# A change to a kernel

A Trainium2 kernel in Tile for eight cores. Each change is traced through the code before it is run; then its result is given, and at the end why.

## The inputs

From the reference program:

~~~python
D_MODEL = 1024
BATCH = 1
SEQ = 512
DEPTH = 1
FOX_HEADS = 8
FOX_HEAD_DIM = D_MODEL // 16
GLA_HEADS = 4
GLA_HEAD_K = D_MODEL // 16
GLA_HEAD_V = D_MODEL // 8
GLA_GATE_RANK = 16
GLA_GATE_TAU = 16.0
GLA_CHUNK = 64
Q_BLOCK = 128
FOX_W = FOX_HEADS * FOX_HEAD_DIM
GLA_KW = GLA_HEADS * GLA_HEAD_K
GLA_VW = GLA_HEADS * GLA_HEAD_V
D_MIX = FOX_W + GLA_VW
IN_SPLITS = (FOX_W, FOX_W, FOX_W, FOX_HEADS, GLA_KW, GLA_KW, GLA_VW, GLA_VW, GLA_GATE_RANK)
D_IN = FOX_W * 3 + FOX_HEADS + GLA_KW * 2 + GLA_VW * 2 + GLA_GATE_RANK
N_MEM = 256
MEM_HEADS = 4
MEM_HEAD_DIM = D_MODEL // MEM_HEADS
D_FF = 2816
MACARON_W = 0.5
RMS_EPS = 1e-6
kernel_name = "fox_gla_hymba_macaron_sandwich_layer"
_drawn_inputs = setup_float32
def setup_float32(seed: int = 0) -> dict:
    key = jax.random.key(0)
    ks = jax.random.split(key, 24)
    L = DEPTH
    return {
        "x": jax.random.normal(ks[0], (BATCH, SEQ, D_MODEL), jnp.float32),
        "mem": jax.random.normal(ks[1], (BATCH, N_MEM, D_MODEL), jnp.float32),
        "ffn1_g_pre": _gain(ks[2], (L, D_MODEL)),
        "ffn1_w_gu": _normal(ks[3], (L, D_MODEL, 2 * D_FF), D_MODEL ** -0.5),
        "ffn1_w_down": _normal(ks[4], (L, D_FF, D_MODEL), D_FF ** -0.5),
        "ffn1_g_post": _gain(ks[5], (L, D_MODEL)),
        "mix_g_pre": _gain(ks[6], (L, D_MODEL)),
        "mix_w_in": _normal(ks[7], (L, D_MODEL, D_IN), D_MODEL ** -0.5),
        "mix_w_a2": _normal(ks[8], (L, GLA_GATE_RANK, GLA_KW), GLA_GATE_RANK ** -0.5),
        "mix_b_a": _normal(ks[9], (L, GLA_KW), 0.1),
        "mix_b_f": _normal(ks[10], (L, FOX_HEADS), 0.1),
        "mix_g_gla": _gain(ks[11], (L, GLA_VW)),
        "mix_w_out": _normal(ks[12], (L, D_MIX, D_MODEL), D_MIX ** -0.5),
        "mix_g_post": _gain(ks[13], (L, D_MODEL)),
        "mem_g_pre": _gain(ks[14], (L, D_MODEL)),
        "mem_g_kv": _gain(ks[15], (L, D_MODEL)),
        "mem_w_q": _normal(ks[16], (L, D_MODEL, D_MODEL), D_MODEL ** -0.5),
        "mem_w_kv": _normal(ks[17], (L, D_MODEL, 2 * D_MODEL), D_MODEL ** -0.5),
        "mem_w_o": _normal(ks[18], (L, D_MODEL, D_MODEL), D_MODEL ** -0.5),
        "mem_g_post": _gain(ks[19], (L, D_MODEL)),
        "ffn2_g_pre": _gain(ks[20], (L, D_MODEL)),
        "ffn2_w_gu": _normal(ks[21], (L, D_MODEL, 2 * D_FF), D_MODEL ** -0.5),
        "ffn2_w_down": _normal(ks[22], (L, D_FF, D_MODEL), D_FF ** -0.5),
        "ffn2_g_post": _gain(ks[23], (L, D_MODEL)),
    }
def setup_float32(seed=0):
    import zlib
    import numpy as np
    out = dict(_drawn_inputs(seed))
    spreads = {}
    factors = {'ffn1_g_pre': 3.118,
     'ffn1_g_post': 4.366,
     'mix_b_a': 2.702,
     'mix_b_f': 4.321,
     'mix_g_gla': 5.984,
     'mix_g_post': 3.968,
     'mem_g_pre': 5.087,
     'mem_g_kv': 3.385,
     'mem_g_post': 17.116,
     'ffn2_g_pre': 31.357,
     'ffn2_g_post': 45.922}
    for name, (base, spread) in spreads.items():
        noise = np.random.default_rng([zlib.crc32(name.encode()), seed]).standard_normal(out[name].shape)
        drawn = base * np.exp(spread * noise) if base else spread * noise
        out[name] = __import__('jax').numpy.asarray(drawn.astype(out[name].dtype))
    for name, factor in factors.items():
        out[name] = (out[name] * factor).astype(out[name].dtype)
    return out
def setup_inputs():
    return {k: jnp.asarray(v).astype(jnp.bfloat16) for k, v in setup_float32(0).items()}
~~~

## The kernel

This version passes the check below. Parts that the changes do not touch are left out, as marked.

~~~python
import numpy as np
import ml_dtypes
from concourse import mybir, bass
BF = mybir.dt.bfloat16
F32 = mybir.dt.float32
F16 = mybir.dt.float16
F32R = mybir.dt.float32r
ACT = mybir.ActivationFunctionType
ALU = mybir.AluOpType
EPS = 1e-6
G8 = [list(range(8))]
C4 = ("core_a", "core_b")
C8 = ("core_a", "core_b", "hbm")
def input_shard_spec():
    return {
        "x": (None, C8, None),
        "mix_w_a2": (None, None, C4),
        "mix_b_a": (None, C4),
        "mix_b_f": (None, C8),
        "mix_g_gla": (None, C8),
    }
def consts():
    i = np.arange(128)
    cmask = np.where(i[None, :] > i[:, None], 1e30, 0.0).astype(ml_dtypes.bfloat16)
    same = (i[:, None] // 64) == (i[None, :] // 64)
    gmask = np.where(same & (i[:, None] <= i[None, :]), 1.0, 0.0).astype(ml_dtypes.bfloat16)
    pair = ((i[:, None] % 64) == (i[None, :] % 64)).astype(np.float32) / 1024.0
    return np.eye(128).astype(np.float16), np.concatenate([cmask, gmask], axis=1), pair
def kernel(tc, ins, outs):
    nc = tc.nc
    with (
        tc.sbuf_pool(name="sb", bufs=1) as sb,
        tc.psum_pool(name="ps", bufs=1) as ps,
        tc.manual_schedule(engines={mybir.EngineType.PE, mybir.EngineType.SP, mybir.EngineType.DVE, mybir.EngineType.Activation, mybir.EngineType.Pool}),
    ):
        build(tc, nc, ins, outs, sb, ps)
def build(tc, nc, ins, outs, sb, ps):
    V, S, P, T, SP = nc.vector, nc.scalar, nc.gpsimd, nc.tensor, nc.sync
    lo, hi = slice(0, 64), slice(64, 128)
    uid = [0]
    def nm(s):
        uid[0] += 1
        return f"{s}_{uid[0]}"
    def tl(shape, dt, name, tag=None):
        return sb.tile(shape, dt, name=name, tag=tag or name)
    def psb(b, shape=None, dt=F32):
        return ps.tile(shape or [128, 512], dt, name=nm("p"), tag=f"b{b}")
    def after(inst, dep):
        tc.add_manual_dep(inst.ins, dep.ins.name, mybir.DependencyInfo(mybir.DependencyClass.Sync, mybir.DependencyReason.DATA), reason="pace")
    hr = [tl([128, 8, 64], F16, f"hr{t}") for t in range(3)]
    ur = [tl([128, 8, 2, 64], F16, f"ur{j}") for j in range(4)]
    yr = [tl([128, 8, 256], F16, f"yr{j}") for j in range(2)]
    orc = tl([128, 8, 64], F16, "orc")
    kr = tl([128, 8, 256], F16, "kr")
    vr = tl([128, 8, 256], F16, "vr")
    rr = tl([128, 8, 64], F16, "rr")
    rs = [tl([128, 8, 2, 64], F16, f"rs{j}") for j in range(2)]
    gater = tl([128, 8, 64], F16, "gater")
    id_np, msk_np, pair_np = consts()
    id_d = nc.inline_tensor(id_np, name="idc")
# ... lines 61 to 68 left out
    sgn = tl([128, 1], F32, "sgn")
    V.memset(sgn[lo, :], -0.125)
    V.memset(sgn[hi, :], 0.125)
    mhalf = tl([128, 2], F32, "mhalf")
# ... lines 73 to 75 left out
    def preload(func):
        S.activation(warm[:], warm[:], func)
    def ln_exp():
        S.preload_act_table_set("natural_log_exp_and_others")
    eps1 = tl([128, 1], F32, "eps1")
# ... lines 81 to 85 left out
    def heat(n, b):
        d = psb(b)
        for _ in range(n):
            T.matmul(d[:], lhsT=zer[:, 0:128], rhs=zer[:], start=True, stop=True)
# ... lines 90 to 92 left out
    S.dma_start(out=xown[lo, :], in_=x_d[:, 0:512])
    P.dma_start(out=xown[hi, :], in_=x_d[:, 512:1024])
    S.dma_start(out=pairt[:].bitcast(F32), in_=pair_d[:])
    ln_exp()
    P.dma_start(out=id16t[:], in_=id_d[:])
    g1row = tl([8, 128], BF, "g1row")
    P.dma_start(out=g1row[:], in_=ins["ffn1_g_pre"][0].rearrange("(k p) -> k p", p=128))
# ... lines 100 to 103 left out
    def load_gu(name):
        w = tl([128, 2, 8, 352], BF, name, "gu")
        src = ins[name][0].rearrange("(k p) (g n) -> p g k n", p=128, g=2)
        return w, [(lambda g=g, k=k: SP.dma_start(out=w[:, g, k::4], in_=src[:, g, k::4, bass.ds(pid * 352, 352)])) for k in range(4) for g in range(2)]
    def load_down(name, t):
        src = ins[name][0].rearrange("(R h) (e n) -> h R e n", R=8, e=2)
        m = 128 if t < 2 else 96
        w = tl([128, 8, 2, 256], BF, f"{name}{t}", f"dn{t}")
        return w, [(lambda a=a, e=e: SP.dma_start(out=w[0:m, a:a + 4, e], in_=src[t * 128:t * 128 + m, a:a + 4, e, 0:256])) for a in range(0, 8, 4) for e in range(2)]
    def load_down_own(name):
        w = tl([128, 3, 2, 256], BF, name + "o", "dno")
        for t in range(3):
            m = 128 if t < 2 else 96
            src = ins[name][0][bass.ds(pid * 352 + t * 128, m), :].rearrange("p (e n) -> p e n", e=2)
            SP.dma_start(out=w[0:m, t], in_=src[:, :, 256:512])
        return w
    def load_gain_bc(name, tag):
        g = tl([128, 512], BF, name, tag)
        for h in range(2):
            SP.dma_start(out=g[h * 64:(h + 1) * 64, :], in_=ins[name][0:1, h * 512:(h + 1) * 512].broadcast_to([64, 512]))
        return g
    dn1, dn1_go = zip(*(load_down("ffn1_w_down", t) for t in range(3)))
    dn1_go = [g for t in dn1_go for g in t]
# ... lines 127 to 131 left out
    win_s = ins["mix_w_in"][0].rearrange("(k p) n -> p k n", p=128)
    wa = tl([128, 8, 128], BF, "wa")
    wb = tl([128, 8, 128], BF, "wb")
    wv = tl([128, 8, 128], BF, "wv")
    wz = tl([128, 8, 1], BF, "wz")
    wga = tl([128, 8, 16], BF, "wga")
    wd = tl([128, 8, 128], BF, "wd")
    wa2 = tl([16, 64], BF, "wa2")
    bfa = tl([128, 1], BF, "bfa")
    ones = tl([128, 128], F16, "ones")
    at = tl([128, 4, 128], F16, "at")
    vz = tl([128, 4, 2, 64], F16, "vz")
    reset = tl([128, 512], F32, "reset")
    def gains(rows, n, name, b):
        gps = psb(b, [128, n], F32)
        T.matmul(gps[:], lhsT=rows[:], rhs=id16[0:n, 0:n], start=True, stop=True)
        g = tl([128, n], F32, name)
        V.tensor_copy(g[:], gps[:])
        return g
    def rsqrt(ssq, scale, eps, parts=slice(0, 128), w=1, tag=""):
        v = tl([128, w], F32, nm("rv"), f"rv{w}{tag}")
        r = tl([128, w], F32, nm("rr"), f"rr{w}{tag}")
        V.tensor_scalar(out=v[parts, :], in0=ssq, scalar1=scale, scalar2=eps, op0=ALU.mult, op1=ALU.add)
        P.tensor_tensor(out=r[parts, :], in0=v[parts, :], in1=mhalf[parts, 0:w], op=ALU.pow)
        return r
    g1T = tl([128, 8], F32, "g1T")
    st0 = tl([128, 2], F32R, "st0")
    sq0 = tl([128, 512], BF, "sq0", "junk")
    S.activation(sq0[:, 0:256], xown[:, 0:256], ACT.Square, accum_out=st0[:].bitcast(F32)[:, 0:1])
    V.tensor_tensor_reduce(out=sq0[:, 256:512], in0=xown[:, 256:512], in1=xown[:, 256:512], scale=1.0, scalar=0.0, op0=ALU.mult, op1=ALU.add, accum_out=st0[:].bitcast(F32)[:, 1:2])
    with tc.collective(
        replica_groups=G8,
        shared_outs=[t[:] for t in hr] + [u[:] for u in ur + yr] + [orc[:], kr[:], vr[:], rr[:], gater[:]] + [t[:] for t in rs],
        sems=29,
    ) as cc:
        sem = iter(cc.sems)
        def send(dst, src, **kw):
            s = next(sem)
            inc = cc.remote_dma_broadcast_einops(dst, src, remote_sem=s, **kw)
            cc.wait_inc(s, inc, acquire=[dst])
        KS = [0, 4, 1, 5, 2, 6, 3, 7]
        slot = {k: s for s, k in enumerate(KS)}
        def urv(k):
            s = slot[k]
            return ur[s // 2][:, :, s % 2, :]
        def ffn_gu(gu, dno, rs=None, first=lambda: None, hook=lambda: None):
            marks = []
            hss = []
            rf = None if rs is None else rs[:].rearrange("p s k -> p (s k)")
            rf2 = tl([64, 256], F16, nm("rf2"), "rf2")
            def silu(dst, src, f, m, n, tag="qd"):
                if rs is not None:
                    ga = tl([128, n], F32, nm("ga"), tag)
                    V.tensor_tensor(out=ga[0:m, 0:n], in0=src, in1=f, op=ALU.mult)
                    src = ga[0:m, 0:n]
                S.activation(dst, src, ACT.Silu)
            def times(dst, up, gated):
                return V.scalar_tensor_tensor(out=dst, in0=up, scalar=1.0 / 64, in1=gated, op0=ALU.mult, op1=ALU.mult)
            for t in range(2):
                pgu = [psb(2 * t), psb(2 * t + 1)]
                for ka, kb in [(0, 2), (2, 4), (4, 6), (6, 8)] if t == 0 else [(0, 8)]:
                    mms = []
                    for g in range(2):
                        for j, k in list(enumerate(KS))[ka:kb]:
                            mm = T.matmul(pgu[g][:], lhsT=gu[:, g, k, t * 128:t * 128 + 128], rhs=urv(k), start=(j == 0), stop=(j == 7))
                        mms.append(mm)
                    if t == ka == 0:
                        first()
                if t == 0 and rs is not None:
                    P.tensor_copy(rf2[0:32, :], rf[0:32, 0:256])
                    P.tensor_copy(rf2[32:64, :], rf[32:64, 256:512])
                sg = tl([128, 512], F32, nm("sg"), "sg")
                hs = tl([128, 8, 64], F16, nm("hs"), f"hs{t}")
                silu(sg[:], pgu[0][:], rf if rs is not None else None, 128, 512)
                hw = times(hs[:].rearrange("p s k -> p (s k)"), pgu[1][:], sg[:])
                send(hr[t][:], hs[:], rearrange="R p S k -> S p R k")
                marks.append((mms[0], mms[1], hw))
                hss.append(hs)
            hook()
            hs = tl([128, 8, 64], F16, nm("hs"), "hs2")
            hf = hs[:].rearrange("p s k -> p (s k)")
            sg = tl([128, 512], F32, nm("sg"), "sg")
            sg2 = tl([128, 256], F32, nm("sg2"), "kd")
            pa, pb = psb(4), psb(5, [128, 256])
            for j, k in enumerate(KS):
                for g in range(2):
                    mm = T.matmul(pa[g * 64:g * 64 + 64, :], lhsT=gu[:, g, k, 256:320], rhs=urv(k), start=(j == 0), stop=(j == 7))
            for j, k in enumerate(KS):
                for g in range(2):
                    for e in range(2):
                        q = g * 64 + e * 32
                        mm2 = T.matmul(pb[q:q + 32, :], lhsT=gu[:, g, k, 320:352], rhs=urv(k)[:, 4 * e:4 * e + 4, :], start=(j == 0), stop=(j == 7))
            silu(sg[hi, :], pa[lo, :], rf[lo, :] if rs is not None else None, 64, 512)
            silu(sg2[hi, :], pb[lo, :], rf2[:] if rs is not None else None, 64, 256, "sp2")
            times(hf[lo, :], pa[hi, :], sg[hi, :])
            for e in range(2):
                q = slice(64 + e * 32, 96 + e * 32)
                hw = times(hf[64:96, e * 256:e * 256 + 256], pb[q, :], sg2[q, :])
            send(hr[2][0:96], hs[0:96], rearrange="R p S k -> S p R k")
            marks.append((mm, mm2, hw))
            hss.append(hs)
            return marks, ffn_part(dno, hss)
        def own_mm(f, ops, mid={}, tail=4):
            def mm(n, c):
                lhsT, w = ops[n]
                k = min(256, w.shape[2] - c * 256)
                for h in range(2):
                    T.matmul(f[c][h * 64:(h + 1) * 64, 0:k], lhsT=lhsT, rhs=w[:, h, c * 256:c * 256 + k], start=(n == 0), stop=(n == len(ops) - 1))
# ... lines 240 to 250 left out
            def part(t, j):
                m = 128 if t < 2 else 96
                for e in range(2):
                    T.matmul(pp[j][e][:], lhsT=w[0:m, t, e, j * 128:j * 128 + 128], rhs=hs[t][0:m].rearrange("p s k -> p (s k)"), start=(t == 0), stop=(t == 2))
            def end():
                last = []
                for j in range(2):
                    part(2, j)
                for j in range(2):
                    pst = tl([128, 8, 2, 64], F16, nm("pst"), f"pst{j}")
                    for e in range(2):
                        last.append((S.copy if e == 0 else V.tensor_copy)(pst[:, :, e, :], pp[j][e][:].rearrange("p (s k) -> p s k", s=8)))
                    send(rs[j][:].rearrange("p s e k -> p s (e k)"), pst[:].rearrange("p s e k -> p s (e k)"), rearrange="R p S k -> S p R k")
                return last
# ... lines 265 to 285 left out
        def total(b, cols, w):
            tot = psb(b, [128, w])
            for i, c in enumerate(cols):
                T.matmul(tot[:], lhsT=pair, rhs=c, start=(i == 0), stop=(i == len(cols) - 1))
            return tot
        def power(src, eps, name, scale=1.0):
            v = tl([128, 1], F32, nm(name), name + "v")
            r = tl([128, 1], F32, nm(name), name)
            S.activation(v[:], src, ACT.Ln, bias=eps[:], scale=scale)
            S.activation(r[:], v[:], ACT.Exp, scale=-0.5)
            return r
        def turn_send(h, r2, g, banks, gather):
            dr = tl([128, 128], F16, nm("dr"), "dr0")
            V.tensor_scalar(out=dr[:], in0=id16, scalar1=r2[:], scalar2=None, op0=ALU.mult)
            uT = tl([128, 8, 64], F16, nm("uT"), "uT")
            pts = []
            for c in range(4):
                pt = psb(banks[c], [128, 2, 64])
                T.matmul(pt[:].rearrange("p h t -> p (h t)"), lhsT=h[:, c * 128:(c + 1) * 128], rhs=dr[:], start=True, stop=True)
                pts.append(pt)
            first = last = None
            for c in range(4):
                last = V.tensor_tensor(
                    out=uT[:, 2 * c:2 * c + 2, :],
                    in0=pts[c][:],
                    in1=g.rearrange("p (h c) -> p c h", h=2)[:, c, :].unsqueeze(2).broadcast_to([128, 2, 64]),
                    op=ALU.mult,
                )
                first = first or last
                if gather:
                    send(ur[c][:].rearrange("p r k t -> p r (k t)"), uT[:, 2 * c:2 * c + 2, :].rearrange("p k t -> p (k t)"), repeat="R p f -> S p R f")
            return first
        def post(f, res, ms, gpost, ff, g, tag, banks, gather, late, fills):
            st = tl([128, 6], F32R, nm("st"), "st")
            sf = [st[:].bitcast(F32)[:, i:i + 1] for i in (0, 1, 2, 4, 3, 5)]
            fg = tl([128, 512], F16, nm("fg"), "ptmp")
            j1 = tl([128, 512], BF, nm("junk"), "junk")
            j2 = tl([128, 512], BF, nm("junk"), "junk2")
            o = [slice(0, 256), slice(256, 512)]
            for c in range(2):
                S.activation(j1[:, o[c]], f[c][:], ACT.Square, scale=2.0 if ff else 1.0, accum_out=sf[c])
            def product(c):
                V.tensor_tensor(out=fg[:, o[c]], in0=f[c][:], in1=gpost[:, o[c]], op=ALU.mult)
            def cross(c):
                V.tensor_tensor_reduce(out=j2[:, o[c]], in0=fg[:, o[c]], in1=res[:, o[c]], scale=2.0, scalar=0.0, op0=ALU.mult, op1=ALU.add, accum_out=sf[4 + c])
            def square(c):
                S.activation(j1[:, o[c]], fg[:, o[c]], ACT.Square, accum_out=sf[2 + c])
            dr = tl([128, 128], F16, nm("dr"), "dr0")
            dr2 = tl([128, 128], F16, nm("dr"), "dr1")
            h = tl([128, 512], F16, nm("h"), tag)
            uT = tl([128, 8, 64], F16, nm("uT"), "uT")
            product(0)
            if late:
                cross(0)
                product(1)
            else:
                product(1)
                cross(0)
# ... lines 344 to 356 left out
            pts = {}
            def turn(src, d, cs, **kw):
                for c in cs:
                    if c not in pts:
                        pts[c] = psb(banks[2 + c], [128, 2, 64])
                    T.matmul(pts[c][:].rearrange("p h t -> p (h t)"), lhsT=src[:, c * 128:(c + 1) * 128], rhs=d, **kw)
# ... lines 363 to 368 left out
            def sums():
                tot2.append(psb(banks[1], [128, 2]))
                for c in range(2):
                    T.matmul(tot2[0][:], lhsT=pair, rhs=st[:, 2 + 2 * c:4 + 2 * c], start=(c == 0), stop=(c == 1))
            def power2():
                V.tensor_copy(s2[:], tot2[0][:])
                V.tensor_scalar(out=q1[:], in0=s2[:, 0:1], scalar1=r[:], scalar2=s2[:, 1:2], op0=ALU.mult, op1=ALU.add)
                S.activation(r2v[:], q1[:], ACT.Ln, bias=ms[:], scale=r[:])
                S.activation(r2[:], r2v[:], ACT.Exp, scale=-0.5)
            def make_h():
                V.scalar_tensor_tensor(out=h[:], in0=fg[:], scalar=r[:], in1=res[:], op0=ALU.mult, op1=ALU.add)
            if late:
                turn(res, id16, range(2), start=True, stop=False)
                fills[1]()
                turn(res, id16, range(2, 4), start=True, stop=False)
                turn(fg, dr[:], range(4), start=False, stop=True)
                sums()
                fills[2]()
            else:
                fills[1]()
                sums()
# ... lines 390 to 392 left out
                fills[2]()
                turn(h, dr2[:], range(4), start=True, stop=True)
            fills[3]()
            last = None
            for c in range(4):
                if not gather and c == 2:
                    for e in range(2):
                        S.activation(uT[:, 2 * c + e, :], pts[c][:, e, :], ACT.Copy, scale=g[:, 4 * e + c:4 * e + c + 1])
                    power2()
                else:
                    evac = V.tensor_tensor(
                        out=uT[:, 2 * c:2 * c + 2, :],
                        in0=pts[c][:],
                        in1=g.rearrange("p (h c) -> p c h", h=2)[:, c, :].unsqueeze(2).broadcast_to([128, 2, 64]),
                        op=ALU.mult,
                    )
                if gather:
                    last = evac if c == 0 or not late else last
                    send(ur[c][:].rearrange("p r k t -> p r (k t)"), uT[:, 2 * c:2 * c + 2, :].rearrange("p k t -> p (k t)"), repeat="R p f -> S p R f")
                    if late and c == 0:
                        power2()
            if late:
                V.tensor_scalar(out=dr2[:, 0:64], in0=id16[:, 0:64], scalar1=r2[:], scalar2=late, op0=ALU.mult, op1=ALU.mult)
                make_h()
            V.tensor_scalar(out=q2[:], in0=q1[:], scalar1=r[:], scalar2=ms[:], op0=ALU.mult, op1=ALU.add)
            fills[4]()
            return h, q2, uT, last, dr2[:, 0:64]
        def spread(dr, b):
            pd = psb(b, [128, 64])
            T.matmul(pd[:], lhsT=ones[:], rhs=dr, start=True, stop=True)
            ro = tl([128, 64], F16, nm("ro"), "ro")
            return ro, S.copy(ro[:], pd[:])
        wgaT = tl([16, 8, 128], BF, "wgaT", "tb")
        nbfa = tl([128, 1], F32, "nbfa")
        gtps = []
        def fold():
            for j in range(2):
                gtps.append(psb(2 + j, [16, 4, 128]))
                for k in range(4):
                    T.matmul(gtps[j][:, k, :], lhsT=wga[:, 4 * j + k, :], rhs=id16, start=True, stop=True)
        def fold_end():
            for j in range(2):
                S.copy(wgaT[:, 4 * j:4 * j + 4, :], gtps[j][:])
            gep = psb(6, [128, 8, 64])
            for k in range(8):
                T.matmul(gep[:, k, :], lhsT=wgaT[:, k, :], rhs=wa2[:], start=True, stop=True)
            S.copy(wd[:, :, 0:64], wz[:].broadcast_to([128, 8, 64]))
            S.copy(wd[:, :, 64:128], gep[:])
            preload(ACT.Softplus)
        gT = tl([128, 32], F32, "gT")
        g16 = tl([128, 32], F32, "g16")
        def all_gains():
            gps = psb(7, [128, 32])
            T.matmul(gps[:], lhsT=gain_rows[:], rhs=id16[0:32, 0:32], start=True, stop=True)
            V.tensor_copy(gT[:], gps[:])
            V.tensor_scalar(out=g16[:], in0=gps[:], scalar1=1.0 / 16, scalar2=None, op0=ALU.mult)
        tot0 = total(0, [st0[:, 0:1], st0[:, 1:2]], 1)
        heat(2, 6)
        gps = psb(1, [128, 8])
        T.matmul(gps[:], lhsT=g1row[:], rhs=id16[0:8, 0:8], start=True, stop=True)
        rx = power(tot0[:], eps1, "r1")
        preload(ACT.Silu)
        V.tensor_copy(g1T[:], gps[:])
        msx = tl([128, 1], F32, "msx")
        V.tensor_scalar(out=msx[:], in0=tot0[:], scalar1=EPS, scalar2=None, op0=ALU.add)
        heat(1, 6)
        sent0 = turn_send(xown, rx, g1T[:], [2, 3, 4, 5], True)
        heat(5, 6)
        P.dma_start(out=wa2[:], in_=ins["mix_w_a2"][0])
        P.dma_start(out=bfa[lo, :], in_=ins["mix_b_f"][0:1, 0:1].broadcast_to([64, 1]))
        P.dma_start(out=bfa[hi, :], in_=ins["mix_b_a"][0].rearrange("(p o) -> p o", o=1))
        for j, n in enumerate(gnames):
            P.dma_start(out=gain_rows[j * 8:(j + 1) * 8, :], in_=ins[n][0].rearrange("(k p) -> k p", p=128))
        for p in (lo, hi):
            P.dma_start(out=glag[p, :], in_=ins["mix_g_gla"][0].rearrange("(p o) -> p o", o=1))
        P.memset(ones[:], 1.0)
        P.memset(at[:], 0.0)
        P.memset(vz[:], 0.0)
        P.memset(reset[:], 1.0)
        P.memset(reset[hi, :].rearrange("p (c t) -> p c t", c=8)[:, :, 0:1], 0.0)
        after(gu1_go[7](), sent0)
        dn1_go[0]()
        dn1_go[1]()
        dno1 = load_down_own("ffn1_w_down")
        for go in dn1_go[2:5]:
            go()
        marks, part1 = ffn_gu(gu1, dno1, hook=all_gains)
        gp_ffn1 = tl([128, 512], BF, "ffn1_g_post", "gpa")
        after(dn1_go[5](), marks[0][2])
        dn1_go[6]()
        after(dn1_go[7](), marks[1][2])
        for go in dn1_go[8:12]:
            go()
        ln_exp()
        f1, sums1 = ffn_down(dn1, part1)
        for h in range(2):
            SP.dma_start(out=gp_ffn1[h * 64:(h + 1) * 64, :], in_=ins["ffn1_g_post"][0:1, h * 512:(h + 1) * 512].broadcast_to([64, 512]))
        SP.dma_start(out=wga[:], in_=win_s[:, :, 3080:3096])
        SP.dma_start(out=wz[:], in_=win_s[:, :, bass.ds(pid + 1536, 1)])
        for i, (dst, off) in enumerate((
            (wb[:, :, 0:64], pid * 64 + 512), (wb[:, :, 64:128], head * 64 + 1800),
            (wa[:, :, 0:64], pid * 64), (wa[:, :, 64:128], head * 64 + 1544),
        )):
            ld = SP.dma_start(out=dst, in_=win_s[:, :, bass.ds(off, 64)])
            if i == 1:
                after(ld, sums1[-1])
        mt_ = [tl([128, 1024], BF, f"mt{i}", ["mt0", "mt1"][i]) for i in range(2)]
        for i in range(2):
# ... lines 501 to 503 left out
        def mem_turn_in():
            for b in range(4):
                mps.append(psb([5, 0, 7, 6][b], [128, 2, 256]))
                for kk in range(2):
                    for i in range(2):
                        T.matmul(mps[b][:, kk, i * 128:(i + 1) * 128], lhsT=mt_[i][:, (b * 2 + kk) * 128:(b * 2 + kk + 1) * 128], rhs=id16, start=True, stop=True)
# ... lines 510 to 513 left out
        P.tensor_scalar(out=nbfa[:], in0=bfa[:], scalar1=-1.0, scalar2=None, op0=ALU.mult)
# ... lines 515 to 523 left out
        rmem = rsqrt(ssq[:], 1.0 / 1024, EPS, w=2)
        wgr = tl([128, 8, 64], BF, "wgr")
        wkv = tl([128, 8, 256], BF, "wkv")
        wkv_s = ins["mem_w_kv"][0].rearrange("(k p) (g n) -> p k g n", p=128, g=2)
        SP.dma_start(out=msk[:], in_=msk_d[:])
        for dst, off in ((wv[:, :, 0:64], pid * 64 + 1024), (wv[:, :, 64:128], pid * 64 + 2056)):
            SP.dma_start(out=dst, in_=win_s[:, :, bass.ds(off, 64)])
        after(SP.dma_start(out=wgr[:], in_=win_s[:, :, bass.ds(pid * 64 + 2568, 64)]), sent1)
        for g in range(2):
            SP.dma_start(out=wkv[:, :, g * 128:(g + 1) * 128], in_=wkv_s[:, :, g, bass.ds(pid * 128, 128)])
        wout = tl([128, 8, 1024], BF, "wout", "wo")
        src = ins["mix_w_out"][0].rearrange("(g R p) n -> g p R n", g=2, p=64)
        for r in range(0, 8, 4):
            for g in range(2):
                SP.dma_start(out=wout[g * 64:(g + 1) * 64, r:r + 4, :], in_=src[g, :, r:r + 4, :])
        gp_mix = load_gain_bc("mix_g_post", "gpb")
        pz, pa, pb = psb(1), psb(2), psb(3)
        pv = psb(4, [128, 4, 128])
        for w, pp, ka, kb in (
            (wd, pz, 0, 2), (wb, pb, 0, 1), (wd, pz, 2, 4), (wb, pb, 1, 2), (wd, pz, 4, 6), (wb, pb, 2, 3),
            (wd, pz, 6, 8), (wb, pb, 3, 8), (wa, pa, 0, 8),
        ):
            for j, k in list(enumerate(KS))[ka:kb]:
                T.matmul(pp[:], lhsT=w[:, k, :], rhs=urv(k), start=(j == 0), stop=(j == 7))
        def v_proj(i):
            for j, k in enumerate(KS):
                for b in range(2):
                    T.matmul(pv[b * 64:(b + 1) * 64, i, :], lhsT=ur[slot[k] // 2][:, 2 * i + b, slot[k] % 2, :], rhs=wv[:, k, :], start=(j == 0), stop=(j == 7))
        sp = tl([128, 512], F32, "sp", "ta")
        cs = tl([128, 512], F32, "cs")
        S.activation(sp[:], pz[:], ACT.Softplus, bias=nbfa[:], scale=-1.0)
        preload(ACT.Tanh)
        V.tensor_tensor_scan(out=cs[:], data0=reset[:], data1=sp[:], initial=0.0, op0=ALU.mult, op1=ALU.subtract)
        cbc = tl([128, 512], F32, "cbc")
        V.tensor_copy(cbc[lo, :], cs[lo, :])
        P.tensor_copy(cbc[hi, :], cs[lo, :])
        md = []
        for i in range(2):
            d = tl([128, 128], F16, nm("dr"), f"dr{i}")
            V.tensor_scalar(out=d[:], in0=id16, scalar1=rmem[:, i:i + 1], scalar2=None, op0=ALU.mult)
            md.append(d)
        rbp = psb(5, [128, 256])
        for i in range(2):
            T.matmul(rbp[:, i * 128:(i + 1) * 128], lhsT=ones[:], rhs=md[i][:], start=True, stop=True)
        v_proj(0)
        fqs = [tl([128, 128], F16, "fqa"), tl([128, 384], F16, "fqb")]
        fk = tl([128, 512], F16, "fk")
        rbc = tl([128, 256], F16, "rbc")
        S.activation(fk[:], pb[:], ACT.Copy)
        eb = tl([128, 512], F32, "eb", "sg")
        enb = tl([128, 512], F32, "enb", "tb")
        S.activation(enb[hi, :], cs[hi, :], ACT.Exp, scale=-1.0 / 16)
        S.activation(eb[hi, :], cs[hi, :], ACT.Exp, scale=1.0 / 16)
        S.activation(fqs[0][:], pa[:, 0:128], ACT.Copy, scale=sgn[:])
        S.activation(fqs[1][:], pa[:, 128:512], ACT.Copy, scale=sgn[:])
        S.copy(rbc[:], rbp[:])
        qdr = tl([128, 512], F32R, "qd")
        kdr = tl([128, 512], F32R, "kd")
        qd, kd = qdr[:].bitcast(F32), kdr[:].bitcast(F32)
        qh = tl([128, 512], F16, "qh", "hs0")
        ke = tl([128, 512], F16, "ke", "hs2")
        dsc = tl([128, 64, 8], F32, "dsc")
        vv = tl([128, 4, 128], F16, "vv")
        V.tensor_tensor(out=kd[hi, :], in0=fk[hi, :], in1=enb[hi, :], op=ALU.mult)
        dec = eb[hi, :].rearrange("p (c t) -> p c t", c=8)[:, :, 63:64]
        P.tensor_tensor(out=ke[hi, :].rearrange("p (c t) -> p c t", c=8), in0=kd[hi, :].rearrange("p (c t) -> p c t", c=8), in1=dec.broadcast_to([64, 8, 64]), op=ALU.mult)
        V.tensor_copy(dsc[hi], eb[hi, :].rearrange("p (c t) -> p t c", c=8)[:, 63:64, :].broadcast_to([64, 64, 8]))
        V.memset(dsc[hi, :, 0:1], 0.0)
        P.tensor_tensor(out=qd[hi, 0:128], in0=fqs[0][hi, :], in1=eb[hi, 0:128], op=ALU.mult)
        P.tensor_tensor(out=qd[hi, 128:512], in0=fqs[1][hi, :], in1=eb[hi, 128:512], op=ALU.mult)
        P.tensor_copy(qh[hi, :], qd[hi, :])
        scs = []
        for i in range(4):
            n = (i + 1) * 128
            sc = psb([0, 6, 7, 1][i])
            scs.append(sc)
            T.matmul(sc[:, 0:n], lhsT=fqs[0][lo, :] if i == 0 else fqs[1][lo, i * 128 - 128:n - 128], rhs=fk[lo, 0:n], start=True, stop=False)
            T.matmul(sc[:, i * 128:n], lhsT=id16, rhs=cmask, start=False, stop=True)
        for i in (1, 2, 3):
            v_proj(i)
        pkt = psb(3, [128, 4, 64], F16)
        for i in range(4):
            T.transpose(pkt[:, i, :], ke[hi, i * 128:(i + 1) * 128], id16[hi, hi])
        pat = psb(5, [128, 4, 64])
        for i in range(4):
            for b in range(2):
                c = slice((2 * i + b) * 64, (2 * i + b) * 64 + 64)
                T.matmul(pat[b * 64:(b + 1) * 64, i, :], lhsT=kdr[hi, c], rhs=qdr[hi, c], start=True, stop=True)
        grp = psb(2, [128, 256])
        def gr_proj(a, b):
            for j, k in list(enumerate(KS))[a:b]:
                for e in range(2):
                    T.matmul(grp[e * 64:(e + 1) * 64, :], lhsT=wgr[:, k, :], rhs=urv(k)[:, 4 * e:4 * e + 4, :], start=(j == 0), stop=(j == 7))
        prs, dgs, lss = [], [], []
        def softmax(i):
            n = (i + 1) * 128
            ss = tl([128, 512], F32, nm("ss"), f"ss{i % 2}")
            mx = tl([128, 1], F32, nm("mx"), f"mx{i}")
            V.tensor_tensor_reduce(out=ss[:, 0:n], in0=scs[i][:, 0:n], in1=cbc[:, 0:n], scale=1.0, scalar=3e38, op0=ALU.add, op1=ALU.min, accum_out=mx[:])
            pr = tl([128, 512], F16, nm("pr"), ["pr0", "pr1", "pr2", "hs1"][i])
            ls = tl([128, 1], F32, nm("ls"), f"ls{i}")
            S.activation(pr[:, 0:n], ss[:, 0:n], ACT.Exp, bias=mx[:], scale=-1.0, accum_out=ls[:])
            prs.append(pr)
            lss.append(ls)
        def recip(i):
            dg = tl([128, 128], F16, nm("dg"), f"dg{i}")
            rl = tl([128, 1], F32, nm("rl"), f"rl_{i}")
            V.reciprocal(rl[:], lss[i][:])
            V.tensor_scalar(out=dg[:], in0=id16, scalar1=rl[:], scalar2=None, op0=ALU.mult)
            dgs.append(dg)
        pts = [None] * 4
        def turn(i):
            pT = psb([3, 6, 7, 1][i])
            for j in range(i + 1):
                T.matmul(pT[:, j * 128:(j + 1) * 128], lhsT=prs[i][:, j * 128:(j + 1) * 128], rhs=dgs[i][:], start=True, stop=True)
            pts[i] = (pT, tl([128, 512], F16, nm("pTs"), ["pTs0", "pTs1", "junk", "junk2"][i]))
        def turned(i):
            pT, o = pts[i]
            n = (i + 1) * 128
            S.copy(o[:, 0:n], pT[:, 0:n])
        ken = tl([128, 4, 64], F16, "ken")
        for i in range(4):
            softmax(i)
        S.copy(vz[lo, :, 0, :], pv[lo, :, 64:128])
        S.copy(vz[hi, :, 1, :], pv[hi, :, 64:128])
        S.copy(vv[:], pv[:])
        recip(0)
        recip(1)
        recip(2)
        V.tensor_copy(ken[:], pkt[:])
        recip(3)
        def mask(b):
            V.tensor_tensor(out=at[b * 64:(b + 1) * 64, :, b * 64:(b + 1) * 64], in0=pat[b * 64:(b + 1) * 64], in1=gmask[b * 64:(b + 1) * 64, b * 64:(b + 1) * 64].unsqueeze(1).broadcast_to([64, 4, 64]), op=ALU.mult)
        mask(0)
        psc = psb(0, [128, 64, 8])
        for i in range(4):
            T.matmul(psc[hi, :, 2 * i:2 * i + 2].rearrange("p v b -> p b v"), lhsT=ken[:, i, :], rhs=vz[:, i, :, :], start=True, stop=True)
        for i in range(4):
            turn(i)
        for i in range(4):
            turned(i)
        stt = tl([128, 64, 8], F16, "stt")
        V.tensor_tensor_scan(out=stt[hi].rearrange("p v c -> p (v c)"), data0=dsc[hi].rearrange("p v c -> p (v c)"), data1=psc[hi].rearrange("p v c -> p (v c)"), initial=0.0, op0=ALU.mult, op1=ALU.add)
        mask(1)
        gr_proj(0, 4)
        pxo = psb(4)
        def fox_pv(i):
            n = (i + 1) * 128
            for j in range(i + 1):
                T.matmul(pxo[lo, i * 128:n], lhsT=vv[:, j, 0:64], rhs=pts[i][1][:, j * 128:(j + 1) * 128], start=(j == 0), stop=(j == i))
        ge = tl([128, 256], F32, "ge", "ta")
        gv = tl([128, 256], F16, "gv", "tb")
        gate = tl([128, 512], F16, "gate")
        ggl = tl([128, 1], F32, "ggl")
        P.tensor_copy(ggl[:], glag[:])
        oT = tl([128, 512], F16, "oT")
        pgo = [psb(7, [128, 256]), psb(6, [128, 256])]
        fox_pv(0)
        fox_pv(1)
        gr_proj(4, 8)
        fox_pv(2)
        fox_pv(3)
        S.activation(ge[:], grp[:], ACT.Tanh, scale=0.5)
        S.copy(oT[lo, :], pxo[lo, :])
        ln_exp()
        V.scalar_tensor_tensor(out=gv[:], in0=ge[:], scalar=1.0, in1=grp[:], op0=ALU.add, op1=ALU.mult)
        for i in range(2):
            for c in range(4 * i, 4 * i + 4):
                if c > 0:
                    T.matmul(pgo[i][hi, (c % 4) * 64:(c % 4) * 64 + 64], lhsT=stt[hi, :, c - 1], rhs=qh[hi, c * 64:(c + 1) * 64], start=(c % 4 == i ^ 1), stop=False)
            for j in (2 * i, 2 * i + 1):
                for a, b in [(0, 64), (64, 128)] if j == 0 else [(0, 128)]:
                    T.matmul(pgo[i][hi, (j % 2) * 128 + a:(j % 2) * 128 + b], lhsT=vv[:, j, 64:128], rhs=at[:, j, a:b], start=False, stop=(j % 2 == 1))
            osent = V.tensor_copy(oT[hi, i * 256:i * 256 + 256], pgo[i][hi, :])
        send(orc[:], oT[:].rearrange("p (s k) -> p s k", s=8), rearrange="R p S k -> S p R k")
        for e, p in enumerate((lo, hi)):
            gate_inst = V.tensor_scalar(out=gate[hi, e * 256:(e + 1) * 256], in0=gv[p, :], scalar1=ggl[p, :], scalar2=None, op0=ALU.mult)
        send(gater[hi], gate[hi, :].rearrange("p (s k) -> p s k", s=8), rearrange="R p S k -> S p R k")
        wq_ = [tl([128, 4, 1024], BF, f"wq{i}", ["wqa", "wqb"][i]) for i in range(2)]
        wq_s = ins["mem_w_q"][0].rearrange("(k p) n -> p k n", p=128)
        for k, n in ((0, 2), (4, 1), (5, 1), (2, 2), (6, 2)):
            ld = SP.dma_start(out=wq_[k // 4][:, k % 4:k % 4 + n, :], in_=wq_s[:, k:k + n, :])
            if k == 5:
                after(ld, gate_inst)
        kvp, vps = psb(0, [128, 256]), psb(5, [128, 256])
        ks = tl([128, 256], F16, "ks")
        vs = tl([128, 256], F16, "vs")
        for k in range(8):
            T.matmul(kvp[:], lhsT=wkv[:, k, 0:128], rhs=memT[:, k, :], start=(k == 0), stop=(k == 7))
        def mem_v(i):
            for k in range(8):
                T.matmul(vps[:, i * 128:i * 128 + 128], lhsT=memT[:, k, i * 128:(i + 1) * 128], rhs=wkv[:, k, 128:256], start=(k == 0), stop=(k == 7))
        mem_v(0)
        osq = tl([128, 8, 64], F16, "osq")
        S.activation(osq[hi, 0:4], orc[hi, 0:4], ACT.Square)
        V.tensor_tensor(out=osq[hi, 4:8], in0=orc[hi, 4:8], in1=orc[hi, 4:8], op=ALU.mult)
        pn = psb(6, [128, 4, 64])
        for h in range(0, 4, 2):
            for j in range(2):
                T.matmul(pn[hi, h:h + 2, :], lhsT=ones[hi, 0:64], rhs=osq[hi, 2 * h:2 * h + 4, :].rearrange("p (h j) t -> p j h t", j=2)[:, j], start=(j == 0), stop=(j == 1))
        lnb = tl([128, 4, 64], F32, "lnb")
        rb = tl([128, 4, 64], F16, "rb")
        S.activation(lnb[hi], pn[hi], ACT.Ln, bias=eps4[hi], scale=4.0 / 128)
        S.activation(rb[hi], lnb[hi], ACT.Exp, scale=-0.5)
        og = tl([128, 8, 64], F16, "og", "ta")
        V.tensor_tensor(out=og[hi], in0=orc[hi], in1=gater[hi], op=ALU.mult)
        for i in range(2):
            V.tensor_tensor(
                out=orc[hi, 4 * i:4 * i + 4].rearrange("p (h j) t -> p h j t", j=2),
                in0=og[hi, 4 * i:4 * i + 4].rearrange("p (h j) t -> p h j t", j=2),
                in1=rb[hi, 2 * i:2 * i + 2].unsqueeze(2).broadcast_to([64, 2, 2, 64]),
                op=ALU.mult,
            )
        mem_v(1)
        for i in range(2):
            S.activation(vs[:, i * 128:i * 128 + 128], vps[:, i * 128:i * 128 + 128], ACT.Copy, scale=rmem[:, i:i + 1])
        k_inst = V.tensor_tensor(out=ks[:], in0=kvp[:], in1=rbc[:], op=ALU.mult)
        send(kr[:], ks[:], repeat="R p f -> S p R f")
        send(vr[:], vs[:], repeat="R p f -> S p R f")
        heat(2, 4)
        mp = [psb(4, [128, 256]), psb(7, [128, 256])]
        own_mm(mp, [(orc[:, r, :], wout[:, r, :].rearrange("p (h n) -> p h n", h=2)) for r in range(8)])
        h2, q2, u2T, _, dr2 = post(
            mp, h1, q1, gp_mix, False, g16[:, gi["mem"]:gi["mem"] + 8], "h2", [1, 2, 3, 6, 4, 7], False, 1.0,
            [lambda: heat(2, 0), lambda: heat(2, 0), lambda: None, lambda: None, lambda: None],
        )
# ... lines 750 to 752 left out
        for k in range(0, 8, 2):
            ld = SP.dma_start(out=wo[k // 4][:, k % 4:k % 4 + 2, :], in_=wo_s[:, k:k + 2, :])
            if k == 0:
                after(ld, k_inst)
# ... lines 757 to 764 left out
        def scores(hh):
            pS = psb(6 + hh, [128, 256])
            pSs.append(pS)
            for k in range(2):
                for par in range(2):
                    R = (hh * 2 + par) * 2 + k
                    T.matmul(pS[par * 64:(par + 1) * 64, :], lhsT=qm[:, R, :], rhs=kr[:, R, :], start=(k == 0), stop=(k == 1))
# ... lines 772 to 775 left out
        PT = tl([128, 2, 2, 128], F16, "PT", "pr1")
        om = tl([128, 8, 64], F16, "om", "pTs0")
        def mem_max(hh):
            V.tensor_reduce(out=nmx[:, hh:hh + 1], in_=pSs[hh][:], axis=mybir.AxisListType.X, op=ALU.max, negate=True)
            S.activation(pe[:, hh, :], pSs[hh][:], ACT.Exp, bias=nmx[:, hh:hh + 1], accum_out=lm[:, hh:hh + 1])
# ... lines 781 to 792 left out
        def mem_turn(hh):
            V.reciprocal(rm[:, hh:hh + 1], lm[:, hh:hh + 1])
            dg = tl([128, 128], F16, nm("dg"), f"dg{hh}")
            V.tensor_scalar(out=dg[:], in0=id16, scalar1=rm[:, hh:hh + 1], scalar2=None, op0=ALU.mult)
            pPT = psb(hh, [128, 2, 128])
            for i in range(2):
                T.matmul(pPT[:, i, :], lhsT=pe[:, hh, i * 128:(i + 1) * 128], rhs=dg[:], start=True, stop=True)
            S.copy(PT[:, hh], pPT[:])
        def mem_out(hh):
            pO = psb(4 + hh, [128, 4, 64])
            for rr in range(4):
                R = hh * 4 + rr
                for i in range(2):
                    T.matmul(pO[:, rr, :], lhsT=vr[:, R, i * 128:i * 128 + 128], rhs=PT[:, hh, i, (rr // 2) * 64:(rr // 2) * 64 + 64], start=(i == 0), stop=(i == 1))
            V.tensor_copy(om[:, hh * 4:hh * 4 + 4], pO[:])
# ... lines 808 to 822 left out
        def factors():
            ro3, inst = spread(dr3, 7)
            preload(ACT.Silu)
            send(rr[:], ro3[:], repeat="R p f -> S p R f")
            ro3_inst.append(inst)
# ... lines 828 to 842 left out
        V.tensor_scalar(out=epsr[:], in0=q3[:], scalar1=EPS / (1024 * 256), scalar2=None, op0=ALU.mult)
# ... lines 844 to 860 left out
~~~

## The check

Each version is built for the chip and then run in the instruction-level simulator with its race detector on. The run must end, and the outputs must be finite and agree with the reference within bounds. A version can fail by a data race, a semaphore race, a deadlock, NaN or inf, wrong values, a read of memory that it has not written, or a refusal by the build. The simulator fills memory that was never written with NaN and refuses most reads of bytes that still belong to an earlier tile. Tile gives a tile its slot at its first write; tiles of one tag take their slots in the order in which the code first writes them, while other ready work may be reordered; a deadlock over slots is found when the kernel is built.

## Change 1, to the kernel above

~~~diff
--- before.py
+++ after.py
@@ -48,7 +48,7 @@
     def after(inst, dep):
         tc.add_manual_dep(inst.ins, dep.ins.name, mybir.DependencyInfo(mybir.DependencyClass.Sync, mybir.DependencyReason.DATA), reason="pace")
     hr = [tl([128, 8, 64], F16, f"hr{t}") for t in range(3)]
-    ur = [tl([128, 8, 2, 64], F16, f"ur{j}") for j in range(4)]
+    ur = [tl([128, 2, 8, 64], F16, f"ur{j}") for j in range(4)]
     yr = [tl([128, 8, 256], F16, f"yr{j}") for j in range(2)]
     orc = tl([128, 8, 64], F16, "orc")
     kr = tl([128, 8, 256], F16, "kr")
@@ -140,7 +140,6 @@
     bfa = tl([128, 1], BF, "bfa")
     ones = tl([128, 128], F16, "ones")
     at = tl([128, 4, 128], F16, "at")
-    vz = tl([128, 4, 2, 64], F16, "vz")
     reset = tl([128, 512], F32, "reset")
     def gains(rows, n, name, b):
         gps = psb(b, [128, n], F32)
@@ -173,7 +172,7 @@
         slot = {k: s for s, k in enumerate(KS)}
         def urv(k):
             s = slot[k]
-            return ur[s // 2][:, :, s % 2, :]
+            return ur[s // 2][:, s % 2]
         def ffn_gu(gu, dno, rs=None, first=lambda: None, hook=lambda: None):
             marks = []
             hss = []
@@ -313,7 +312,7 @@
                 )
                 first = first or last
                 if gather:
-                    send(ur[c][:].rearrange("p r k t -> p r (k t)"), uT[:, 2 * c:2 * c + 2, :].rearrange("p k t -> p (k t)"), repeat="R p f -> S p R f")
+                    send(ur[c][:], uT[:, 2 * c:2 * c + 2, :], repeat="R p k t -> S p k R t")
             return first
         def post(f, res, ms, gpost, ff, g, tag, banks, gather, late, fills):
             st = tl([128, 6], F32R, nm("st"), "st")
@@ -408,7 +407,7 @@
                     )
                 if gather:
                     last = evac if c == 0 or not late else last
-                    send(ur[c][:].rearrange("p r k t -> p r (k t)"), uT[:, 2 * c:2 * c + 2, :].rearrange("p k t -> p (k t)"), repeat="R p f -> S p R f")
+                    send(ur[c][:], uT[:, 2 * c:2 * c + 2, :], repeat="R p k t -> S p k R t")
                     if late and c == 0:
                         power2()
             if late:
@@ -467,7 +466,6 @@
             P.dma_start(out=glag[p, :], in_=ins["mix_g_gla"][0].rearrange("(p o) -> p o", o=1))
         P.memset(ones[:], 1.0)
         P.memset(at[:], 0.0)
-        P.memset(vz[:], 0.0)
         P.memset(reset[:], 1.0)
         P.memset(reset[hi, :].rearrange("p (c t) -> p c t", c=8)[:, :, 0:1], 0.0)
         after(gu1_go[7](), sent0)
@@ -539,16 +537,12 @@
         gp_mix = load_gain_bc("mix_g_post", "gpb")
         pz, pa, pb = psb(1), psb(2), psb(3)
         pv = psb(4, [128, 4, 128])
-        for w, pp, ka, kb in (
-            (wd, pz, 0, 2), (wb, pb, 0, 1), (wd, pz, 2, 4), (wb, pb, 1, 2), (wd, pz, 4, 6), (wb, pb, 2, 3),
-            (wd, pz, 6, 8), (wb, pb, 3, 8), (wa, pa, 0, 8),
-        ):
+        for w, pp, ka, kb in ((wd, pz, 0, 6), (wb, pb, 0, 1), (wd, pz, 6, 8), (wb, pb, 1, 8), (wa, pa, 0, 8)):
             for j, k in list(enumerate(KS))[ka:kb]:
                 T.matmul(pp[:], lhsT=w[:, k, :], rhs=urv(k), start=(j == 0), stop=(j == 7))
         def v_proj(i):
             for j, k in enumerate(KS):
-                for b in range(2):
-                    T.matmul(pv[b * 64:(b + 1) * 64, i, :], lhsT=ur[slot[k] // 2][:, 2 * i + b, slot[k] % 2, :], rhs=wv[:, k, :], start=(j == 0), stop=(j == 7))
+                T.matmul(pv[:, i, :], lhsT=urv(k)[:, 2 * i:2 * i + 2, :].rearrange("p r t -> p (r t)"), rhs=wv[:, k, :], start=(j == 0), stop=(j == 7))
         sp = tl([128, 512], F32, "sp", "ta")
         cs = tl([128, 512], F32, "cs")
         S.activation(sp[:], pz[:], ACT.Softplus, bias=nbfa[:], scale=-1.0)
@@ -604,16 +598,18 @@
         pkt = psb(3, [128, 4, 64], F16)
         for i in range(4):
             T.transpose(pkt[:, i, :], ke[hi, i * 128:(i + 1) * 128], id16[hi, hi])
+        grp = psb(2, [128, 256])
+        def gr_proj(a, b):
+            for j, k in list(enumerate(KS))[a:b]:
+                for e in range(2):
+                    T.matmul(grp[e * 64:(e + 1) * 64, :], lhsT=wgr[:, k, :], rhs=urv(k)[:, 4 * e:4 * e + 4, :], start=(j == 0), stop=(j == 7))
+        gr_proj(0, 4)
         pat = psb(5, [128, 4, 64])
         for i in range(4):
             for b in range(2):
                 c = slice((2 * i + b) * 64, (2 * i + b) * 64 + 64)
                 T.matmul(pat[b * 64:(b + 1) * 64, i, :], lhsT=kdr[hi, c], rhs=qdr[hi, c], start=True, stop=True)
-        grp = psb(2, [128, 256])
-        def gr_proj(a, b):
-            for j, k in list(enumerate(KS))[a:b]:
-                for e in range(2):
-                    T.matmul(grp[e * 64:(e + 1) * 64, :], lhsT=wgr[:, k, :], rhs=urv(k)[:, 4 * e:4 * e + 4, :], start=(j == 0), stop=(j == 7))
+        gr_proj(4, 8)
         prs, dgs, lss = [], [], []
         def softmax(i):
             n = (i + 1) * 128
@@ -644,28 +640,27 @@
         ken = tl([128, 4, 64], F16, "ken")
         for i in range(4):
             softmax(i)
-        S.copy(vz[lo, :, 0, :], pv[lo, :, 64:128])
-        S.copy(vz[hi, :, 1, :], pv[hi, :, 64:128])
         S.copy(vv[:], pv[:])
         recip(0)
         recip(1)
+        V.tensor_copy(ken[:], pkt[:])
         recip(2)
-        V.tensor_copy(ken[:], pkt[:])
-        recip(3)
         def mask(b):
             V.tensor_tensor(out=at[b * 64:(b + 1) * 64, :, b * 64:(b + 1) * 64], in0=pat[b * 64:(b + 1) * 64], in1=gmask[b * 64:(b + 1) * 64, b * 64:(b + 1) * 64].unsqueeze(1).broadcast_to([64, 4, 64]), op=ALU.mult)
         mask(0)
+        mask(1)
+        recip(3)
+        for i in range(3):
+            turn(i)
         psc = psb(0, [128, 64, 8])
         for i in range(4):
-            T.matmul(psc[hi, :, 2 * i:2 * i + 2].rearrange("p v b -> p b v"), lhsT=ken[:, i, :], rhs=vz[:, i, :, :], start=True, stop=True)
-        for i in range(4):
-            turn(i)
+            for b in range(2):
+                T.matmul(psc[hi, :, 2 * i + b], lhsT=ken[b * 64:(b + 1) * 64, i, :], rhs=vv[b * 64:(b + 1) * 64, i, 64:128], start=True, stop=True)
+        turn(3)
         for i in range(4):
             turned(i)
         stt = tl([128, 64, 8], F16, "stt")
         V.tensor_tensor_scan(out=stt[hi].rearrange("p v c -> p (v c)"), data0=dsc[hi].rearrange("p v c -> p (v c)"), data1=psc[hi].rearrange("p v c -> p (v c)"), initial=0.0, op0=ALU.mult, op1=ALU.add)
-        mask(1)
-        gr_proj(0, 4)
         pxo = psb(4)
         def fox_pv(i):
             n = (i + 1) * 128
@@ -680,21 +675,19 @@
         pgo = [psb(7, [128, 256]), psb(6, [128, 256])]
         fox_pv(0)
         fox_pv(1)
-        gr_proj(4, 8)
         fox_pv(2)
+        for i in range(2):
+            for j in (2 * i, 2 * i + 1):
+                T.matmul(pgo[i][hi, (j % 2) * 128:(j % 2) * 128 + 128], lhsT=vv[:, j, 64:128], rhs=at[:, j, :], start=(j == 2 * i), stop=False)
         fox_pv(3)
         S.activation(ge[:], grp[:], ACT.Tanh, scale=0.5)
         S.copy(oT[lo, :], pxo[lo, :])
-        ln_exp()
         V.scalar_tensor_tensor(out=gv[:], in0=ge[:], scalar=1.0, in1=grp[:], op0=ALU.add, op1=ALU.mult)
         for i in range(2):
-            for c in range(4 * i, 4 * i + 4):
-                if c > 0:
-                    T.matmul(pgo[i][hi, (c % 4) * 64:(c % 4) * 64 + 64], lhsT=stt[hi, :, c - 1], rhs=qh[hi, c * 64:(c + 1) * 64], start=(c % 4 == i ^ 1), stop=False)
-            for j in (2 * i, 2 * i + 1):
-                for a, b in [(0, 64), (64, 128)] if j == 0 else [(0, 128)]:
-                    T.matmul(pgo[i][hi, (j % 2) * 128 + a:(j % 2) * 128 + b], lhsT=vv[:, j, 64:128], rhs=at[:, j, a:b], start=False, stop=(j % 2 == 1))
-            osent = V.tensor_copy(oT[hi, i * 256:i * 256 + 256], pgo[i][hi, :])
+            for c in range(max(4 * i, 1), 4 * i + 4):
+                T.matmul(pgo[i][hi, (c % 4) * 64:(c % 4) * 64 + 64], lhsT=stt[hi, :, c - 1], rhs=qh[hi, c * 64:(c + 1) * 64], start=False, stop=(c % 4 == 3))
+            (S.copy if i == 0 else V.tensor_copy)(oT[hi, i * 256:i * 256 + 256], pgo[i][hi, :])
+        ln_exp()
         send(orc[:], oT[:].rearrange("p (s k) -> p s k", s=8), rearrange="R p S k -> S p R k")
         for e, p in enumerate((lo, hi)):
             gate_inst = V.tensor_scalar(out=gate[hi, e * 256:(e + 1) * 256], in0=gv[p, :], scalar1=ggl[p, :], scalar2=None, op0=ALU.mult)
~~~

### Trace

1. The diff, in order.
- `ur[j]` goes from [128, 8, 2, 64] to [128, 2, 8, 64], still 2048 bytes per partition.
- `vz` goes, with its memset and its two ScalarE copies (1024 bytes per partition freed).
- `urv(k)` becomes `ur[s // 2][:, s % 2]`.
- Both `ur` sends take `repeat="R p k t -> S p k R t"`.
- The projection order of `wd`, `wb` and `wa` is regrouped (banks 1, 3, 2).
- `v_proj` issues one 128-column matmul per k (bank 4).
- `grp` (tag `b2`) and `gr_proj` move ahead of and behind `pat` (bank 5).
- `ken`, `recip`, `mask` and `turn` are reordered.
- `psc` (bank 0) is filled by eight matmuls with K=64.
- `pgo` (banks 7, 6) gets its intra-chunk part first; the first evacuation goes to ScalarE; `ln_exp()` moves later.

2. Does the new `ur` layout agree between writer and readers? The sender's chunk c holds `uT[:, 2c:2c+2, :]`, shape [128, 2, 64], and core R's block lands at `ur[c][:, k, R, :]`. Slot 0 is KS[0]=0, read as `ur[0][:, 0]`; slot 1 is k=4, `ur[0][:, 1]`; slot 5 is k=6, `ur[2][:, 1]`; slot 7 is k=7, `ur[3][:, 1]`. The old form put slot parity in dim 2, so the same (k, R, t) is named. Each `urv(k)` is now [128, 8, 64] with 512 contiguous elements. The number of sends and of semaphores taken from `cc.sems` does not change, and each `wait_inc` acquires the whole `ur[c]`. The layout agrees.

3. Is `v_proj` the same sum? For i=0 the lhsT is blocks 0 and 1, 128 columns; block b becomes output partitions b*64 to b*64+63, which is what the two old matmuls wrote. For i=3 it is blocks 6 and 7. In each i, start falls on j=0 and clears the bits of bank 4 only; the four i groups run one after another, so no open group loses its bits. Closed.

4. The projections: `wd` takes j 0..5 then 6..7, `wb` 0 then 1..7, `wa` 0..7. Each has all eight j, with one start and one stop, in its own bank 1, 3 or 2. Interleaving in different banks is harmless.

5. Can the earlier `grp` deadlock on tag `b2`? The previous holder is `pa`, read by the two `fqs` copies on ScalarE. Those depend on the `wa` matmuls, issued earlier on TensorE, and on `sgn`. Nothing in them waits for `grp`. The `wgr` load waits for `sent1`, which belongs to the earlier phase. `grp` is then read by `Tanh` and by `gv`, after j=7 has been issued. No cycle.

6. DVE order is now recip 0, recip 1, `ken`, recip 2, `mask(0)`, `mask(1)`, recip 3. `ken` needs `pkt`, the masks need `pat`, all issued on TensorE before `turn`. `turn(0)` takes bank 3 after `ken` has read `pkt`; `turn(1)` and `turn(2)` take banks 6 and 7 after softmax 1 and 2; `turn(3)` takes bank 1 after softmax 3. None of the DVE reads waits on a later matmul, so the reorder does not hang.

7. `psc` before: `lhsT=ken[:, i, :], rhs=vz[:, i, :, :]`, K=128, with `vz` zero in the half that does not belong to b. Now: `lhsT=ken[b * 64:(b + 1) * 64, i, :], rhs=vv[b * 64:(b + 1) * 64, i, 64:128]`. `vv` is written by `S.copy(vv[:], pv[:])`, all partitions, before this read. Output `psc[hi, :, 2 * i + b]` is 64 partitions by 64 elements at a step of 8; i=0,b=0 is column 0 of each group, i=1,b=1 column 3, i=3,b=1 column 7. The chunk sums are arithmetically the same, and eight disjoint columns are each started and stopped, so a cleared bit costs nothing. The values are right if the writes land.

8. Do two of those writes meet in the bank? Operands at partitions 0..63 select rows 0..63 of the array; operands at 64..127 select rows 64..127. The output starts at partition 64 in both. So b=0 is tile (0, 64), b=1 is tile (64, 64): different row tiles, disjoint row groups, both writing bank 0, quadrants 2 and 3. The list on TensorE is i0b0, i0b1, i1b0, ..., i3b1, with nothing between. The Trainium skill's PSUM page states that different row tiles must not access one bank at the same time, that software must synchronize them, and that such writes raise a collision at four or more fp32 columns per matmul; here there are 64.

9. Does anything order the neighbours? Each is a plain `T.matmul` on one queue into one tile. `manual_schedule` fixes their order and no `after` stands between them. The Trainium skill's TensorE page says matmuls complete in program order, but also that matmuls of different row groups run at once, with starts about 4 ns apart. Completion order therefore does not separate 64-column streams. The generated dependencies for two TensorE instructions are queue order only, which does not cover row tiles. The suspicion stands for i=0 (b=0, b=1), for i=1 and up to i=3, and for each step from b=1 to the next b=0.

10. Do other printed matmuls pair disjoint row tiles in one bank? `pat` uses `kdr[hi, c]` for both b: one row tile, two column tiles. `sc` uses rows 0..63 and then K=128 with `id16`, which overlaps those rows. `pgo` pairs K=128 with `stt[hi]`, again overlapping. `pn` uses `hi` only. So the `psc` pair is a new kind of access; the removed `vz` had kept both halves in K=128 matmuls.

11. `pgo`, i=0: j=0 starts, clearing the bits of bank 7 on the `hi` quadrants and writing columns 0..127; j=1 without start overwrites columns 128..255, whose bits are clear. Then c=1, 2, 3 add at 64, 128, 192 with stop at c=3. For i=1: j=2 starts, j=3 overwrites, c=4..7 add at 0, 64, 128, 192. `at` is written whole by its memset and both masks before the read. Sums are complete.

12. Evacuation: `S.copy` reads bank 7 while TensorE may fill bank 6, different banks. `oT[hi, 0:256]` and `oT[hi, 256:512]` are both written before the send. Copy is filler in every activation set, so the later `ln_exp()` is harmless. `osent` is assigned no more, and no printed line reads it.

13. Lines of `ffn_down`, `ffn_part`, `own_mm` and `post` are partly left out; the finding does not touch them.

14. Weighing: layout, tags, sums and order close. The open item is the eight `psc` matmuls, alternating between row tiles 0 and 64 in bank 0 with no wait. A PSUM bank conflict is forecast as the first failure; the remaining doubt is whether the check models concurrency between row tiles.

Verdict before the run: it fails with a data race (chance of passing: 30 in 100).

### Result

The version failed with a data race.

~~~text
concourse.bass_interp.WorkerRaceCondition: Worker process crashed during simulation: 1 (exit code 1), 2 (exit code 1), 3 (exit code 1), 4 (exit code 1), 5 (exit code 1), 6 (exit code 1), 7 (exit code 1), 8 (exit code 1)
Worker 1 raised bass_rust.PsumBankConflict: PSUM bank conflict (core 0): PE WRITE(p_120_830) and the earlier PE WRITE(p_120_830) both use PSUM bank 1, partitions 64-95, and nothing orders them: the earlier instruction is PE instruction #624 and engine PE is only synchronized with PE instructions through #570. PSUM collision: two Tensor Engine matmuls from different row tiles (stationary operands at SBUF partitions 0 and 64, tiling mode 64x64) write the same PSUM bank quadrant (partitions 64-127 and 64-127) without ordering. The PE array runs different row tiles of one tiling mode concurrently; [cut]
Prior Instruction I-831 :  PE Matmult wait:S[Activation_88]>=40 out=[dt.float32@p_120_830_set+32768:[[512, 64], [8, 64]]] in=[dt.float16@vv_698_set+64:[[512, 64], [1, 64]], dt.float16@ken_773_set:[[256, 64], [1, 64]]] start_tensor_calc=True stop_tensor_calc=True tile_size=(64, 64) tile_position=(0, 64) ldweights=False  layer=timed_kernel
Current Instruction I-832 :  PE Matmult out=[dt.float32@p_120_830_set+32769:[[512, 64], [8, 64]]] in=[dt.float16@vv_698_set+32832:[[512, 64], [1, 64]], dt.float16@ken_773_set+16384:[[256, 64], [1, 64]]] start_tensor_calc=True stop_tensor_calc=True tile_size=(64, 64) tile_position=(64, 64) ldweights=False  layer=timed_kernel
Prior Instruction Traceback:
File "kernel.py", line 36, in kernel
build(tc, nc, ins, outs, sb, ps)
File "kernel.py", line 658, in build
T.matmul(psc[hi, :, 2 * i + b], lhsT=ken[b * 64:(b + 1) * 64, i, :], rhs=vv[b * 64:(b + 1) * 64, i, 64:128], start=True, stop=True)
~~~

## Trying a fix

Step 8 found it: I-831 reads `ken` and `vv` at partitions 0-63, I-832 at 64-127; both write `p_120_830`, which is `psc`, unordered; the message is cut. A repair can give all eight matmuls one row tile: zero-padded `ken` halves against whole `vv` keep `vz` gone.

~~~diff
--- before.py
+++ after.py
@@ -141,4 +141,5 @@
     ones = tl([128, 128], F16, "ones")
     at = tl([128, 4, 128], F16, "at")
+    ken = tl([128, 4, 2, 64], F16, "ken")
     reset = tl([128, 512], F32, "reset")
     def gains(rows, n, name, b):
@@ -467,4 +468,5 @@
         P.memset(ones[:], 1.0)
         P.memset(at[:], 0.0)
+        P.memset(ken[:], 0.0)
         P.memset(reset[:], 1.0)
         P.memset(reset[hi, :].rearrange("p (c t) -> p c t", c=8)[:, :, 0:1], 0.0)
@@ -638,5 +640,4 @@
             n = (i + 1) * 128
             S.copy(o[:, 0:n], pT[:, 0:n])
-        ken = tl([128, 4, 64], F16, "ken")
         for i in range(4):
             softmax(i)
@@ -644,5 +645,6 @@
         recip(0)
         recip(1)
-        V.tensor_copy(ken[:], pkt[:])
+        V.tensor_copy(ken[lo, :, 0, :], pkt[lo])
+        V.tensor_copy(ken[hi, :, 1, :], pkt[hi])
         recip(2)
         def mask(b):
@@ -656,5 +658,5 @@
         for i in range(4):
             for b in range(2):
-                T.matmul(psc[hi, :, 2 * i + b], lhsT=ken[b * 64:(b + 1) * 64, i, :], rhs=vv[b * 64:(b + 1) * 64, i, 64:128], start=True, stop=True)
+                T.matmul(psc[hi, :, 2 * i + b], lhsT=ken[:, i, b, :], rhs=vv[:, i, 64:128], start=True, stop=True)
         turn(3)
         for i in range(4):
~~~

All eight `psc` matmuls now have K=128 and one row tile, so queue order suffices; the zero half of `ken` removes the other chunk from each sum. `ken` grows from 512 to 1024 bytes per partition, still 512 below the space used before the change. The early memset precedes both copies. The remaining risk is a second fault in the reordered `pgo` or `grp` lines that the first one hid; their sums and bank order close by the trace. Chance of passing: 87 in 100.

The patched version was refused by the build.

~~~text
[INTERNAL_ERROR] [NCC_INLA001] Unhandled exception with message: === BIR verification failed ===
Reason: Instruction output is consumed by FP32r matmult I-192 but is not rounded to FP32r
Instruction: I-182
Opcode: Activation
Instruction Source: (Activation: I-182)Source Kernel "test_kernel:timed_kernel"File "kernel.py",line 160
~~~

### A second try, on top of the first

The first try's patched lines are absent from the new message, and no collision is reported; whether the race is gone is not shown, since the build refused. Another fault shows. I-182 is the `S.activation` of line 160: it puts its sum into `st0`, an F32R tile, through `accum_out=st0[:].bitcast(F32)[:, 0:1]`, so that write is plain F32. `total(0, [st0[:, 0:1], st0[:, 1:2]], 1)` then reads it as F32R, likely as I-192. The kernel before the change had those lines too, so no printed line tells why the refusal comes only now. A repair must make producer and consumer agree. `sums` and `pat` hold the same slip, `kd` and `qd` being written as F32. Reading F32 in all three matmuls mends them without rounding anything.

~~~diff
--- before.py
+++ after.py
@@ -287,5 +287,5 @@
             tot = psb(b, [128, w])
             for i, c in enumerate(cols):
-                T.matmul(tot[:], lhsT=pair, rhs=c, start=(i == 0), stop=(i == len(cols) - 1))
+                T.matmul(tot[:], lhsT=pairt[:].bitcast(F32), rhs=c.bitcast(F32), start=(i == 0), stop=(i == len(cols) - 1))
             return tot
         def power(src, eps, name, scale=1.0):
@@ -370,5 +370,5 @@
                 tot2.append(psb(banks[1], [128, 2]))
                 for c in range(2):
-                    T.matmul(tot2[0][:], lhsT=pair, rhs=st[:, 2 + 2 * c:4 + 2 * c], start=(c == 0), stop=(c == 1))
+                    T.matmul(tot2[0][:], lhsT=pairt[:].bitcast(F32), rhs=st[:].bitcast(F32)[:, 2 + 2 * c:4 + 2 * c], start=(c == 0), stop=(c == 1))
             def power2():
                 V.tensor_copy(s2[:], tot2[0][:])
@@ -611,5 +611,5 @@
             for b in range(2):
                 c = slice((2 * i + b) * 64, (2 * i + b) * 64 + 64)
-                T.matmul(pat[b * 64:(b + 1) * 64, i, :], lhsT=kdr[hi, c], rhs=qdr[hi, c], start=True, stop=True)
+                T.matmul(pat[b * 64:(b + 1) * 64, i, :], lhsT=kd[hi, c], rhs=qd[hi, c], start=True, stop=True)
         gr_proj(4, 8)
         prs, dgs, lss = [], [], []
~~~

No printed matmul reads an F32R operand any more, so the refused pairing of writer and reader is gone; shapes, banks, starts and stops stay as they were, and the operands lose no precision. The `psc` repair stands. Risks: a left-out line may hold another FP32r matmul, and since no printed line explains why the refusal appeared only now, a further refusal may lie behind it. That weighs more than any doubt about values. Chance of passing: 66 in 100.

The patched version passed the check.

The run confirms both patches together; the patched version was not run on a chip. The first cures the collision: every `psc` matmul now has K=128, one row tile, and `vz` stays gone, at the price of a memset and a second copy. The F32 reads were tested only as a group of three, and give up F32R there. That I-192 is the matmul in `total` was inferred, and `pairt[:]` for `pair` was a guess at a left-out line. Why the refusal came only then stays open.

## Why change 1 failed

The deciding rule stands in the Trainium skill's PSUM page: different row tiles may not write one bank quadrant at the same time, and software must order them. Tile gives two TensorE writes into one tile, with nothing between them as here in `psc`, queue order only. The first kernel was protected by `lhsT=ken[:, i, :]` with K=128, zeros in `vz` separating the chunks.

By the skill the fault is one of the chip too: it reports error 1004 for such writes at four or more fp32 columns, and here each matmul writes 64. This kernel on a chip: not run.

The second rule is the build's, by its message: an output that an FP32r matmul consumes must be rounded to FP32r. Plain F32 operands do not come under it. The kernel before the change passed with the same `st0` lines, so that rule alone does not explain the refusal.

The trace in hindsight. The forecast of change 1 was right, by the real cause. Step 8 decided it, finding tiles (0, 64) and (64, 64) on partitions 64-127; step 9 found nothing ordering them.

Step 8's "both writing bank 0", said already in step 1 as "`psc` (bank 0)" and repeated in step 14 as "in bank 0", is false: the message says PSUM bank 1. The 0 is only the tag `b0`. The trace's other bank numbers are likewise tags, whose banks nothing printed gives. The recounted slots, the 2048 and 1024 bytes, columns 0, 3 and 7, and the 64-column width hold.

Step 5's "which belongs to the earlier phase" rests on a left-out line, since `sent1` is defined there.

The result settles the doubt whether the check models row-tile concurrency: it does. Step 10 names `kdr`, but no step of the trace weighs the F32R type of an operand, over which the build refused the first try. The patched version passed with the reordered `pgo` and `grp` lines unchanged, so no second fault was found in them.

To carry over. When matmuls of one tiling mode take their operands from different row tiles, as when a zero-padded K=128 matmul is split into partition halves, check whether two of them write the same PSUM bank quadrant with nothing but queue order between them; TensorE queue order does not separate different row tiles of one tiling mode.
